# A change to a kernel

A Trainium2 kernel in Tile for eight cores. Each change is traced through the code before it is run; then its result is given, and at the end why.

## The inputs

From the reference program:

~~~python
D_MODEL = 1024
BATCH = 1
SEQ = 1024
DEPTH = 2
D_MIX = D_MODEL
N_MIXERS = 4
D_GROUP = D_MIX // N_MIXERS
MLA_HEADS = 4
MLA_Q_RANK = D_MODEL // 4
MLA_KV_RANK = D_MODEL // 8
MLA_NOPE = 64
MLA_ROPE = 32
MLA_V = D_GROUP // MLA_HEADS
ROPE_THETA = 10000.0
CONV_WIDTH = 3
CONV_CH = D_GROUP
POOL_WINDOWS = (2, 4, 8, 16)
POOL_GROUPS = len(POOL_WINDOWS)
POOL_CH = D_GROUP // POOL_GROUPS
SWA_HEADS = 4
SWA_KV_HEADS = 2
SWA_HEAD_DIM = D_GROUP // SWA_HEADS
SWA_WINDOW = 128
BLOCK = 128
D_FF = -(-8 * D_MODEL // (3 * 256)) * 256
RMS_EPS = 1e-6
IN_SPLITS = (MLA_Q_RANK, MLA_KV_RANK, MLA_ROPE,
             CONV_CH, CONV_CH, CONV_CH,
             D_GROUP,
             SWA_HEADS * SWA_HEAD_DIM,
             SWA_KV_HEADS * SWA_HEAD_DIM,
             SWA_KV_HEADS * SWA_HEAD_DIM)
D_IN = sum(IN_SPLITS)
kernel_name = "hybrid_parallel_mla_conv_pool_swa"
_drawn_inputs = setup_float32
def setup_float32(seed: int = 0) -> dict:
    key = jax.random.key(0)
    ks = jax.random.split(key, 17)
    f32 = jnp.float32
    def dense(k, shape, fan_in):
        return jax.random.normal(k, shape, f32) * fan_in ** -0.5
    def gain(k, shape):
        return 1.0 + 0.05 * jax.random.normal(k, shape, f32)
    return {
        "x": jax.random.normal(ks[0], (BATCH, SEQ, D_MODEL), f32),
        "attn_norm": gain(ks[1], (DEPTH, D_MODEL)),
        "w_in": dense(ks[2], (DEPTH, D_MODEL, D_IN), D_MODEL),
        "mla_q_norm": gain(ks[3], (DEPTH, MLA_Q_RANK)),
        "w_uq": dense(ks[4], (DEPTH, MLA_Q_RANK, MLA_HEADS * (MLA_NOPE + MLA_ROPE)), MLA_Q_RANK),
        "mla_kv_norm": gain(ks[5], (DEPTH, MLA_KV_RANK)),
        "w_ukv": dense(ks[6], (DEPTH, MLA_KV_RANK, MLA_HEADS * (MLA_NOPE + MLA_V)), MLA_KV_RANK),
        "conv_w": dense(ks[7], (DEPTH, CONV_WIDTH, CONV_CH), CONV_WIDTH),
        "pool_w": dense(ks[8], (DEPTH, POOL_GROUPS, POOL_CH, POOL_CH), POOL_CH),
        "pool_scale": gain(ks[9], (DEPTH, D_GROUP)),
        "swa_sinks": 0.5 * jax.random.normal(ks[10], (DEPTH, SWA_HEADS), f32),
        "mix_norm": gain(ks[11], (DEPTH, D_MIX)),
        "w_o": dense(ks[12], (DEPTH, D_MIX, D_MODEL), D_MIX),
        "ffn_norm": gain(ks[13], (DEPTH, D_MODEL)),
        "w_gate_up": dense(ks[14], (DEPTH, D_MODEL, 2 * D_FF), D_MODEL),
        "w_down": dense(ks[15], (DEPTH, D_FF, D_MODEL), D_FF),
        "final_norm": gain(ks[16], (D_MODEL,)),
    }
def setup_float32(seed=0):
    import zlib
    import numpy as np
    out = dict(_drawn_inputs(seed))
    spreads = {}
    factors = {'mla_q_norm': 2.682}
    for name, (base, spread) in spreads.items():
        noise = np.random.default_rng([zlib.crc32(name.encode()), seed]).standard_normal(out[name].shape)
        drawn = base * np.exp(spread * noise) if base else spread * noise
        out[name] = __import__('jax').numpy.asarray(drawn.astype(out[name].dtype))
    for name, factor in factors.items():
        out[name] = (out[name] * factor).astype(out[name].dtype)
    return out
def setup_inputs():
    return {k: jnp.asarray(v).astype(jnp.bfloat16) for k, v in setup_float32(0).items()}
~~~

## The kernel

This version passes the check below. Parts that the changes do not touch are left out, as marked.

~~~python
import math
from contextlib import ExitStack, contextmanager
import ml_dtypes
import numpy as np
import concourse.bass as bass
import concourse.replica_groups as rg
import concourse.tile as tile
from concourse import mybir
F32 = mybir.dt.float32
BF16 = mybir.dt.bfloat16
ALU = mybir.AluOpType
ACTF = mybir.ActivationFunctionType
# ... lines 13 to 16 left out
L, S, D, DIN, DFF = 2, 1024, 1024, 1952, 2816
# ... lines 18 to 23 left out
HALVES = [(0, 512), (512, 1024)]
PIECES = [(0, 512), (512, 768), (768, 1024)]
CHUNKS = [[0, 1, 2], [3, 4, 5], [6, 7, 8], [9, 10]]
HW = 516
# ... lines 28 to 34 left out
def _tables():
# ... lines 36 to 42 left out
    st = np.tile(toks.T, (4, 1)).reshape(128, 8, 128).transpose(1, 0, 2)
# ... lines 44 to 52 left out
    bias = np.zeros((8, 128, 4, 256), np.float32)
    for b in range(8):
        ok = (dist >= 0) & (dist < 128) & (b * 128 + k >= 0)
        for h in range(4):
            sl = 2.0 ** (-8.0 * (h + 1) / 4)
            bias[b, :, h] = np.where(ok, -sl * dist, NEG)
    band = np.zeros((8, 128, 2, 4, 128), np.float32)
    t = np.arange(128)[None, :]
    for b in range(8):
        for half in range(2):
            src = (np.arange(128) - (128 if half == 0 else 0))[:, None]
# ... lines 64 to 73 left out
def _route(arm, r, me=None):
    base = arm.logical - arm.logical % 8
    src = rg.logical_to_physical_core_id(arm.logical if me is None else base + me, 0)
    dst = rg.logical_to_physical_core_id(base + r, 0)
    to = rg.CoreAddress.from_physical(dst)
# ... lines 79 to 83 left out
def kernel(tc: tile.TileContext, ins: dict, outs: list) -> None:
# ... lines 85 to 87 left out
    t_mask = nc.inline_tensor(mask_np, name="t_mask")
# ... lines 89 to 93 left out
    V, A, P, T, SP = nc.vector, nc.scalar, nc.gpsimd, nc.tensor, nc.sync
    w_in, w_o, wgu, wd = ins["w_in"], ins["w_o"], ins["w_gate_up"], ins["w_down"]
    with ExitStack() as es:
        const = es.enter_context(tc.tile_pool(name="const", bufs=1))
        wpool = es.enter_context(tc.tile_pool(name="wpool", bufs=1))
        fpool = es.enter_context(tc.tile_pool(name="fpool", bufs=1))
        act = es.enter_context(tc.tile_pool(name="act", bufs=1))
        act2 = es.enter_context(tc.tile_pool(name="act2", bufs=2))
        small = es.enter_context(tc.tile_pool(name="small", bufs=4))
        ps = es.enter_context(tc.tile_pool(name="ps", bufs=2, space=bass.MemoryType.PSUM))
# ... lines 104 to 119 left out
            b = wpool.tile([128, 8, 768], BF16, name="wb")
            c = wpool.tile([128, 8, 768], BF16, name="wc", tag="wc")
# ... lines 122 to 129 left out
            w = wpool.tile([128, 8, D], BF16, name="wo", tag="wc")
# ... lines 131 to 151 left out
        wuq, wukv = [], []
        def load_up(l):
# ... lines 154 to 156 left out
            t = const.tile([128, 512], BF16, name="wukv")
            SP.dma_start(out=t[:], in_=ins["w_ukv"][l])
            wukv.append(t)
        def load_poolw(l, eng):
            for g in range(4):
                lo = (g % 2) * 64
                eng.dma_start(out=poolz[lo:lo + 64, g // 2, lo:lo + 64], in_=ins["pool_w"][l, g])
        x_bf = act.tile([128, D], BF16, name="x_bf", tag="rec0")
        SP.dma_start(out=x_bf[:], in_=ins["x"][0, :, :])
        eye = const.tile([128, 128], BF16, name="eye")
        SP.dma_start(out=eye[:], in_=t_eye[:, :])
        grow = const.tile([32, 128], BF16, name="grow")
# ... lines 169 to 171 left out
        tf = const.tile([128, 321], F32, name="tf")
        P.dma_start(out=tf[:], in_=t_f32[bass.ds(pid, 1), :, :].rearrange("o p f -> (o p) f"))
# ... lines 174 to 176 left out
        gq = const.tile([128, L, 256], BF16, name="gq")
        gkv = const.tile([128, L, 128], BF16, name="gkv")
        P.dma_start(out=gkv[:], in_=ins["mla_kv_norm"][:, :].partition_broadcast(128))
        P.dma_start(out=gq[:], in_=ins["mla_q_norm"][:, :].partition_broadcast(128))
        poolz = const.tile([128, 2, 128], BF16, name="poolz")
        V.memset(poolz[:], 0.0)
        load_up(0)
        rows = const.tile([32, 128], BF16, name="rows")
        P.dma_start(out=rows[0:12, :], in_=ins["conv_w"][:, :, :].rearrange("l w (t c) -> (l w t) c", c=128))
        P.dma_start(out=rows[12:16, :], in_=ins["pool_scale"][:, :].rearrange("l (t c) -> (l t) c", c=128))
        P.dma_start(out=rows[16:32, :], in_=ins["mix_norm"][:, :].rearrange("l (t c) -> (l t) c", c=128))
        maskt = const.tile([128, S], BF16, name="maskt")
        biast = const.tile([128, 4, 256], BF16, name="biast")
        band = const.tile([128, 2, 4, 128], BF16, name="band")
        wb, wc = load_mix(0, lambda: bulk(maskt[:], t_mask[bass.ds(pid, 1), :, :].rearrange("o p f -> (o p) f")))
        bulk(band[:], t_band[bass.ds(pid, 1), :, :].rearrange("o p (s g t) -> (o p) s g t", s=2, g=4))
# ... lines 193 to 198 stand in the diff
        ones = const.tile([128, 128], BF16, name="ones")
        V.memset(ones[:], 1.0)
        neghalf = const.tile([128, 1], F32, name="neghalf")
        V.memset(neghalf[:], -0.5)
        qrz = const.tile([128, 4, 128], BF16, name="qrz")
        qsz = const.tile([128, 4, 128], BF16, name="qsz")
        wukT = const.tile([128, 4, 128], BF16, name="wukT")
        for t in (qrz, qsz, wukT):
            V.memset(t[:], 0.0)
        par = const.tile([128, 32], F32, name="par")
        x = const.tile([128, D], F32, name="x")
        eyef = const.tile([128, 128], F32, name="eyef")
        wqr = const.tile([128, 2, 2, 128], BF16, name="wqr")
        cdiag = const.tile([128, 3, 2, 128], BF16, name="cdiag")
        def prep_qr(l):
            src = wuq[l][:].rearrange("p k (h e) -> p k h e", h=4)
            for k in range(2):
                d0 = wqr[:, k, 0, :].rearrange("p (h e) -> p h e", h=4)
                d1 = wqr[:, k, 1, :].rearrange("p (h e) -> p h e", h=4)
                P.tensor_copy(d0[:], src[:, k, :, 64:96])
                P.tensor_copy(d1[:, :, 0:16], src[:, k, :, 80:96])
                P.tensor_copy(d1[:, :, 16:32], src[:, k, :, 64:80])
        def prep_uk(l):
            pt = ps.tile([128, 2, 128], BF16, name="pt", tag="t")
            for h in range(4):
                b = (h % 2) * 64
                T.transpose(pt[b:b + 64, h // 2, :], wukv[l][:, h * 128:h * 128 + 64], eye[:])
            for h in range(4):
                b = (h % 2) * 64
                A.copy(wukT[b:b + 64, h, :], pt[b:b + 64, h // 2, :])
        def prep_conv(l):
            for w in range(3):
                for i in range(2):
                    c = l * 6 + w * 2 + i
                    P.tensor_scalar(cdiag[:, w, i, :], eye[:], par[:, c:c + 1], None, ALU.mult)
        def rstd_of(ssq, n):
            t = small.tile([128, 1], F32, name="rs_t")
            V.tensor_scalar(t[:], ssq, 1.0 / n, EPS, ALU.mult, ALU.add)
            r = small.tile([128, 1], F32, name="rs_r")
            P.tensor_tensor(r[:], t[:], neghalf[:], ALU.pow)
            return r
        def square(src, lo, hi):
            junk = act.tile([128, 512], BF16, name="junk")
            ssq = small.tile([128, 1], F32, name="ssq")
            A.activation(junk[:, 0:hi - lo], src[:, lo:hi], ACTF.Square, accum_out=ssq[:])
            return ssq
        def rms_finish(ss):
            v = small.tile([128, 1], F32, name="rs_v0")
            V.tensor_scalar(v[:], ss[0][:], 1.0 / D, EPS, ALU.mult, ALU.add)
            for i, q in enumerate(ss[1:]):
                w = small.tile([128, 1], F32, name=f"rs_v{i + 1}")
                V.scalar_tensor_tensor(w[:], q[:], 1.0 / D, v[:], ALU.mult, ALU.add)
                v = w
            r = small.tile([128, 1], F32, name="rs_r")
            P.tensor_tensor(r[:], v[:], neghalf[:], ALU.pow)
            return r, v
        def raw_T(accs, pieces, g, ready):
            xb = act.tile([128, D], BF16, name="h", tag="h")
            xT = act.tile([128, 8, 128], BF16, name="hT")
            ss, pts = [], []
            n = len(pieces)
            def evac(i):
                lo, hi = pieces[i]
                k = (hi - lo) // 128
                gc = gcol[:, g + lo // 128:g + hi // 128].unsqueeze(2).to_broadcast([128, k, 128])
                V.tensor_tensor(xT[:, lo // 128:hi // 128, :], pts[i][:, 0:k, :], gc, ALU.mult)
            def trans(i):
                lo, hi = pieces[i]
                pt = ps.tile([128, 4, 128], BF16, name="pt", tag="t")
                for k in range((hi - lo) // 128):
                    T.transpose(pt[:, k, :], xb[:, lo + k * 128:lo + (k + 1) * 128], eye[:])
# ... lines 270 to 285 stand in the diff
            if n == 2:
                evac(0)
            else:
                evac(1)
            trans(n - 1)
            evac(n - 1)
            def x_add():
                for i in range(n - 2 if n == 2 else 1, n):
                    lo, hi = pieces[i]
                    V.tensor_tensor(x[:, lo:hi], accs[i], x[:, lo:hi], ALU.add)
            return xT, ss, x_add
        def row_of(r):
            rw = act2.tile([128, 128], F32, name="rw")
            A.activation(rw[:], ones[:], ACTF.Copy, scale=r[:])
            pr = ps.tile([128, 128], F32, name="prr", tag="t")
            T.matmul(pr[:], rw[:], eyef[:], start=True, stop=True)
# ... lines 302 to 310 stand in the diff
            r, _ = rms_finish(ss)
            h = act.tile([128, D], BF16, name="h", tag="h")
            hT = act.tile([128, 8, 128], BF16, name="hT")
            V.tensor_scalar(h[:, 0:512], src[:, 0:512], r[:], None, ALU.mult)
            A.activation(h[:, 512:1024], src[:, 512:1024], ACTF.Copy, scale=r[:])
            for i in range(2):
                pt = ps.tile([128, 4, 128], BF16, name="pt", tag="t")
                for k in range(4):
                    T.transpose(pt[:, k, :], h[:, i * 512 + k * 128:i * 512 + (k + 1) * 128], eye[:])
                gc = gcol[:, g + i * 4:g + i * 4 + 4].unsqueeze(2).to_broadcast([128, 4, 128])
                V.tensor_tensor(hT[:, i * 4:i * 4 + 4, :], pt[:], gc, ALU.mult)
            return hT
# ... lines 323 to 326 left out
        def send_to(cc, dst, src, to, eight=False):
            (recv,) = cc.sems
            for arm in tc.SwitchCoreId([POOL], n=128):
                pnc, rid, m = _route(arm, to(arm.logical % 8))
                cc.remote_dma(dst, src, remote_sem=recv, pid=pnc, routing_id=rid, dma_engine_mask=_eight(m) if eight else m)
            cc.wait_inc(recv, 8 if eight else 16, acquire=[dst])
        sc = 1.0 / math.sqrt(96.0)
        gcol = const.tile([128, 32], F32, name="gcol")
        pp = ps.tile([128, 128], BF16, name="pt", tag="t")
        T.transpose(pp[:, 0:32], grow[:], eye[0:32, 0:32])
        ss = [square(x_bf, 0, 512), square(x_bf, 512, 1024)]
        A.copy(gcol[:], pp[:, 0:32])
        for l in range(L):
            def col(gi, t):
                c = 16 + l * 8 + gi * 2 + t
                return par[:, c:c + 1]
            def proj(dst, w, c0):
                for k in range(8):
                    T.matmul(dst, w[:, k, c0:c0 + 128], hT[:, k, :], start=(k == 0), stop=(k == 7))
            every = act.tile([128, 8, 384], BF16, name="every")
            with remote(every[:]) as cc:
                if l == 0:
                    hT = norm_T(x_bf, ss, 0)
                    prep_qr(0)
                else:
                    hT = xT
                    rx, vx = rms_finish(ss)
                    ev = small.tile([128, 1], F32, name="ev")
                    V.tensor_scalar(ev[:], vx[:], EPS, None, ALU.mult)
                pkv = ps.tile([128, 160], F32, name="pkv", tag="s")
                for k in range(8):
                    T.matmul(pkv[:], hT[:, k, :], wa[:, k, 256:416], start=(k == 0), stop=(k == 7))
                pcq = ps.tile([128, 256], F32, name="psb", tag="s")
                for k in range(8):
                    T.matmul(pcq[:], hT[:, k, :], wa[:, k, 0:256], start=(k == 0), stop=(k == 7))
                mine = act2.tile([128, 384], BF16, name="mine")
                junk = act.tile([128, 256], BF16, name="junk2")
                ssq = small.tile([128, 1], F32, name="ssq")
                A.activation(junk[:, 0:128], pkv[:, 0:128], ACTF.Square, accum_out=ssq[:])
                def rstd_c(q, n):
                    if l == 0:
                        return rstd_of(q, n)
                    t = small.tile([128, 1], F32, name="rs_t")
                    V.scalar_tensor_tensor(t[:], q, 1.0 / n, ev[:], ALU.mult, ALU.add)
                    r = small.tile([128, 1], F32, name="rs_r")
                    P.tensor_tensor(r[:], t[:], neghalf[:], ALU.pow)
                    return r
                r = rstd_c(ssq[:], 128)
                k1 = small.tile([128, 32], F32, name="k1")
                k2 = small.tile([128, 32], F32, name="k2")
                for o, i0, tab in ((k1[:], 128, tokC), (k2[:, 0:16], 144, tokS[:, 0:16]), (k2[:, 16:32], 128, tokS[:, 16:32])):
                    src = pkv[:, i0:i0 + tab.shape[1]]
                    if l == 0:
                        V.tensor_tensor(o, src, tab, ALU.mult)
                    else:
                        V.scalar_tensor_tensor(o, src, rx[:], tab, ALU.mult, ALU.mult)
                V.scalar_tensor_tensor(mine[:, 128:256], pkv[:, 0:128], r[:], gkv[:, l, :], ALU.mult, ALU.mult)
                krn = act.tile([128, 4, 32], BF16, name="krn")
                V.tensor_tensor(krn[:], k1[:].unsqueeze(1).to_broadcast([128, 4, 32]), k2[:].unsqueeze(1).to_broadcast([128, 4, 32]), ALU.add)
                ssq = small.tile([128, 1], F32, name="ssq")
                A.activation(junk[:], pcq[:], ACTF.Square, accum_out=ssq[:])
                ptc = ps.tile([128, 128], BF16, name="pt", tag="t")
# ... lines 389 to 404 stand in the diff
            rq = rstd_c(ssq[:], 256)
            if l == 0:
                pp = ps.tile([128, 128], BF16, name="pt", tag="t")
# ... lines 408 to 413 stand in the diff
                prep_conv(0)
                P.tensor_copy(eyef[:], eye[:])
                P.tensor_copy(x[:], x_bf[:])
            mine2 = act2.tile([128, HW], BF16, name="mine2")
            st = {}
            def p_kv():
                pv = ps.tile([128, 256], F32, name="pg", tag="g")
                proj(pv[:, 0:128], wb, 256)
                for k in range(8):
                    T.matmul(pv[:, 128:256], hT[:, k, :], wb[:, k, 384:512], start=(k == 0), stop=(k == 7))
                A.copy(mine2[:, 0:256], pv[:])
            def p_two(name, w, c0):
                t = ps.tile([128, 2, 128], F32, name="pg", tag="g")
                proj(t[:, 0, :], w, c0)
                proj(t[:, 1, :], w, c0 + 128)
                st[name] = t
            ucs = act.tile([128, 2, 128], F32, name="ucs")
            zx = act2.tile([128, 2, 130], BF16, name="zx")
            def p_up():
                pup = ps.tile([128, 256], F32, name="pu", tag="g")
                for k in range(8):
                    T.matmul(pup[:], hT[:, k, :], wc[:, k, 512:768], start=(k == 0), stop=(k == 7))
                st["up"] = pup
# ... lines 437 to 451 stand in the diff
                b = (h % 2) * 64
                for k in range(2):
                    T.matmul(pqn[b:b + 64, h // 2, :], wuq[l][:, k, h * 96:h * 96 + 64], cqT[:, k, :], start=(k == 0), stop=(k == 1))
            for m in range(2):
                for k in range(2):
                    T.matmul(pqr[:, m, :], wqr[:, k, m, :], cqT[:, k, :], start=(k == 0), stop=(k == 1))
            qn = act.tile([128, 2, 128], BF16, name="qn")
            A.copy(qn[:], pqn[:])
            q1 = act.tile([128, 128], F32, name="q1")
            q2 = act.tile([128, 128], F32, name="q2")
# ... lines 462 to 468 stand in the diff
            for h in range(4):
                sl = slice(h * 32, (h + 1) * 32)
                V.tensor_tensor(qrz[sl, h, :], q1[sl, :], q2[sl, :], ALU.add)
            qlT = act.tile([128, 4, 128], BF16, name="qlT")
# ... lines 473 to 478 stand in the diff
            def scores(h):
                s = ps.tile([128, 1024], F32, name="psb", tag="s")
                for j in range(2):
                    T.matmul(s[:, j * 512:(j + 1) * 512], qlT[:, h, :], every[:, 4 * j:4 * j + 4, 0:128], start=True, stop=False)
                    T.matmul(s[:, j * 512:(j + 1) * 512], qrz[:, h, :], every[:, 4 * j:4 * j + 4, 256:384], start=False, stop=True)
                st["s", h] = s
            def smax(h):
                sm = act2.tile([128, 1024], F32, name="sm", tag="sm")
                mx = small.tile([128, 1], F32, name="mx")
                V.tensor_tensor_reduce(sm[:], st["s", h][:], maskt[:], 1.0, -3e38, ALU.add, ALU.max, mx[:])
                nm = small.tile([128, 1], F32, name="nm")
                V.tensor_scalar(nm[:], mx[:], -sc, None, ALU.mult)
                st["m", h] = sm, nm
            def sexp(h):
                sm, nm = st["m", h]
                pr = act2.tile([128, 1024], BF16, name="pr", tag="pr")
                A.activation(pr[:], sm[:], ACTF.Exp, bias=nm[:], scale=sc, accum_out=sumA[:, h:h + 1])
                st["p", h] = pr
            def ptrans(h):
                pr = st["p", h]
                pt = ps.tile([128, 8, 128], BF16, name="pt", tag="t")
                for j in range(8):
                    T.transpose(pt[:, j, :], pr[:, j * 128:(j + 1) * 128], eye[:])
                st["t", h] = pt
            def pcopy(h):
                V.tensor_copy(PT[:, :, h, :], st["t", h][:])
            def square_ch(y, gi):
                ysq = act2.tile([128, 2, 128], BF16, name="ysq")
                P.tensor_tensor(ysq[:], y[:], y[:], ALU.mult)
                st["q", gi] = y, ysq
            def ssq_ch(gi):
                y, ysq = st["q", gi]
# ... lines 511 to 519 stand in the diff
                pss = ps.tile([128, 128], F32, name="pss", tag="t")
                T.matmul(pss[:], rw[:], eyef[:], start=True, stop=True)
                ys = act.tile([128, 2, 128], BF16, name=f"ys{gi}")
                for t in range(2):
                    V.scalar_tensor_tensor(ys[:, t, :], y[:, t, :], col(gi, t), pss[:], ALU.mult, ALU.mult)
                st["y", gi] = ys
            def qs_evac():
                pq2 = st["qs"]
                for h in range(4):
                    b, kb = (h % 2) * 64, (h // 2) * 64
                    A.activation(qsz[kb:kb + 64, h, :], pq2[b:b + 64, h // 2, :], ACTF.Copy, scale=0.125)
            def halo_send():
                A.copy(mine2[:, 260:516], st["up"][:])
                send_to(cc, hal[:], mine2[:], lambda r: (r + 1) % 8, eight=True)
                live.close()
            scores(0)
            smax(0)
            scores(1)
            sexp(0)
            smax(1)
            if l == 1:
                p_up()
                wo = load_wo(1)
                for c in (2, 3):
                    load_gu(1, c)
                    load_dn(1, c)
                halo_send()
                scores(2)
                sexp(1)
# ... lines 549 to 557 stand in the diff
                sexp(1)
                A.copy(ucs[:], st["uc"][:])
                smax(2)
                p_two("gc", wc, 0)
                z_make()
                ptrans(0)
                p_up()
                wo = load_wo(0)
                load_dn(0, 0)
                for c in (1, 2, 3):
                    load_gu(0, c)
                    load_dn(0, c)
                sexp(2)
                halo_send()
                pcopy(0)
                scores(3)
            hP = act.tile([128, 8, 128], BF16, name="hP")
# ... lines 575 to 595 stand in the diff
                T.matmul(sw[:], eye[:], biast[:, 2 * p:2 * p + 2, :], start=True, stop=False)
                for i in range(2):
                    h = 2 * p + i
# ... lines 599 to 620 stand in the diff
            for t in range(2):
                T.matmul(pm[:, t, :], poolz[:, t, :], pb[:, t, :], start=True, stop=True)
            yc = act.tile([128, 2, 128], BF16, name="yc")
# ... lines 624 to 635 stand in the diff
                for j in range(8):
# ... lines 637 to 675 stand in the diff
                for j, vv in enumerate((hal, mine2)):
                    T.matmul(pd[:, h, :], spT[:, j, h, :], vv[:, 128 + b:192 + b], start=(j == 0), stop=(j == 1))
# ... lines 678 to 700 stand in the diff
            ydT = act.tile([128, 2, 128], BF16, name="ys3")
# ... lines 702 to 711 stand in the diff
            xT, ss, x_add = raw_T(accs, HALVES, 16 + l * 8, out_proj_3)
            rx, _ = rms_finish(ss)
            x_add()
            fgu, fdn = dict(gus), dict(dns)
            aa = act.tile([128, 2, NFT, 128], BF16, name="aa", tag="PT")
            aT = [aa[:, s] for s in range(2)]
            def gate_up(c, s, mid=None):
                n = len(CHUNKS[c])
                src = xT if s == 0 else hP
                pg = ps.tile([128, 3, 128], F32, name="pg", tag="g")
                pu = ps.tile([128, 3, 128], F32, name="pu", tag="t")
                for u, dst in ((0, pg), (1, pu)):
                    for i in range(n):
                        for k in range(8):
                            T.matmul(dst[:, i, :], fgu[c][:, k, u, i * 128:(i + 1) * 128], src[:, k, :], start=(k == 0), stop=(k == 7))
                    if u == 0 and mid is not None:
                        mid()
                g, u = pg, pu
                if s == 0:
                    rb = st["rr"][:].unsqueeze(1).to_broadcast([128, n, 128])
                    g = act2.tile([128, 3, 128], F32, name="gs", tag="sm")
                    V.tensor_tensor(g[:, 0:n], pg[:, 0:n], rb, ALU.mult)
                    u = act2.tile([128, 3, 128], F32, name="us", tag="sm")
                th = act2.tile([128, 3, 128], F32, name="th", tag="pr")
                A.activation(th[:, 0:n], g[:, 0:n], ACTF.Tanh, scale=0.5)
                if s == 0:
                    V.tensor_tensor(u[:, 0:n], pu[:, 0:n], rb, ALU.mult)
                V.scalar_tensor_tensor(th[:, 0:n], th[:, 0:n], 1.0, g[:, 0:n], ALU.add, ALU.mult)
                f0 = CHUNKS[c][0]
                V.scalar_tensor_tensor(aT[s][:, f0:f0 + n, :], th[:, 0:n], 0.5, u[:, 0:n], ALU.mult, ALU.mult)
            def send_h():
                st["rr"] = row_of(rx)
                hn = normed(xT, st["rr"])
# ... lines 745 to 747 left out
            depth[0] = 2
            if l == 0:
                wa = load_wa(1)
                load_up(1)
                wb, wc = load_mix(1, lambda: None)
                load_poolw(1, SP)
                SP.dma_start(out=fing[:], in_=ins["final_norm"][:].partition_broadcast(128))
# ... lines 755 to 762 stand in the diff
                for j in range(2):
                    down(accP[j][:], 1, cs, j * 512, (j + 1) * 512)
            rec = act.tile([128, D], BF16, name="rec")
            with remote(rec[:], ring=True) as cc:
                gate_up(1, 0)
                gate_up(0, 1)
                gate_up(1, 1)
                if l == 1:
                    fall = wpool.tile([128, 8, D], BF16, name="fall", tag="wc")
                    P.memset(fall[:, 1:8, :], 0.0)
                accP = [ps.tile([128, 512], F32, name="psb", tag="s") for _ in range(2)]
# ... lines 774 to 784 left out
                for j in range(2):
                    down(accP[j][:], 1, [2, 3], j * 512, (j + 1) * 512)
                    (A.copy if j == 0 else V.tensor_copy)(snd[:, j * 512:(j + 1) * 512], accP[j][:])
                send_to(cc, rec[:], snd[:], lambda r: r ^ 1)
            if l == L - 1:
                last = ExitStack()
                fin = last.enter_context(tc.collective(replica_groups=GROUPS, shared_outs=[fall[:]], sems=2, alternate_barrier_sems=True))
# ... lines 792 to 800 stand in the diff
            ss = []
            for i, (lo, hi) in enumerate(PIECES):
                down_o(i)
                V.tensor_tensor(x[:, lo:hi], accO[i], x[:, lo:hi], ALU.add)
                ss.append(square(x, lo, hi))
        r, _ = rms_finish(ss)
        fo = act.tile([128, D], BF16, name="fo", tag="h")
        for j in range(2):
            sl = slice(j * 512, (j + 1) * 512)
            V.scalar_tensor_tensor(fo[:, sl], x[:, sl], r[:], fing[:, sl], ALU.mult, ALU.mult)
        for arm in tc.SwitchCoreId([POOL], n=128):
# ... lines 812 to 814 left out
            for j in range(2):
                sl = slice(j * 512, (j + 1) * 512)
                if me == 0:
                    n = sum(bin(_route(arm, 0, me=k)[2]).count("1") for k in range(1, 8))
                    fin.wait_inc(fin.sems[j], n, acquire=[fall[:, :, sl]])
                else:
                    pnc, rid, m = _route(arm, 0)
                    fin.remote_dma(fall[:, me, sl], fo[:, sl], remote_sem=fin.sems[j], pid=pnc, routing_id=rid, dma_engine_mask=m)
# ... lines 823 to 825 left out
        for j in range(2):
            sl = slice(j * 512, (j + 1) * 512)
            SP.dma_start(out=ov[:, 1:5, sl], in_=fall[:, 1:5, sl])
            A.dma_start(out=ov[:, 5:8, sl], in_=fall[:, 5:8, sl])
~~~

## The check

Each version is built for the chip and then run in the instruction-level simulator with its race detector on. The run must end, and the outputs must be finite and agree with the reference within bounds. A version can fail by a data race, a semaphore race, a deadlock, NaN or inf, wrong values, a read of memory that it has not written, or a refusal by the build. The simulator fills memory that was never written with NaN and refuses most reads of bytes that still belong to an earlier tile. Tile gives a tile its slot at its first write; tiles of one tag take their slots in the order in which the code first writes them, while other ready work may be reordered; a deadlock over slots is found when the kernel is built.

## Change 1, to the kernel above

~~~diff
--- before.py
+++ after.py
@@ -193,6 +193,7 @@
         bulk(biast[:], t_bias[bass.ds(pid, 1), :, :].rearrange("o p (h k) -> (o p) h k", h=4))
         sinkb = const.tile([128, L, 4], BF16, name="sinkb")
         SP.dma_start(out=sinkb[:], in_=ins["swa_sinks"][:, :].partition_broadcast(128))
+        nsinkb = const.tile([128, L, 4], F32, name="nsinkb")
         load_poolw(0, SP)
         load_gu(0, 0)
         fing = const.tile([128, D], BF16, name="fing")
@@ -270,16 +271,20 @@
                 pts.append(pt)
             ready(0)
             for i, (lo, hi) in enumerate(pieces):
+                if i == 2:
+                    ready(2, lambda: (trans(0), trans(1)))
+                    evac(0)
                 if n == 3 and i == 0:
                     V.tensor_tensor(x[:, lo:hi], accs[i], x[:, lo:hi], ALU.add)
                     A.copy(xb[:, lo:hi], x[:, lo:hi])
                 else:
                     V.tensor_tensor(xb[:, lo:hi], accs[i], x[:, lo:hi], ALU.add)
-                if i == 1:
-                    evac(0) if n == 3 else None
                 if i < n - 1:
-                    ready(i + 1)
-                    trans(i)
+                    if n == 2:
+                        ready(1)
+                        trans(0)
+                    elif i == 0:
+                        ready(1)
                 if n == 3 or i == 1:
                     for q in ((i,) if n == 3 else (0, 1)):
                         ss.append(square(xb, *pieces[q]))
@@ -302,9 +307,11 @@
             rr = act.tile([128, 128], F32, name="rr")
             A.copy(rr[:], pr[:])
             return rr
-        def normed(xT, rr):
+        def normed(xT, rr, between=()):
             h = act.tile([128, 8, 128], BF16, name="hTn")
             for i in (0, 4):
+                for f in between if i else ():
+                    f()
                 V.tensor_tensor(h[:, i:i + 4, :], xT[:, i:i + 4, :], rr[:].unsqueeze(1).to_broadcast([128, 4, 128]), ALU.mult)
             return h
         def norm_T(src, ss, g):
@@ -389,16 +396,13 @@
                 T.transpose(ptc[:], mine[:, 128:256], eye[:])
                 ptk = ps.tile([128, 128], BF16, name="pt", tag="t")
                 T.transpose(ptk[:], krn[:].rearrange("p h e -> p (h e)"), eye[:])
+                V.tensor_copy(mine[:, 0:128], ptc[:])
+                A.copy(mine[:, 256:384], ptk[:])
                 if l == 1:
                     rr = row_of(rx)
-                V.tensor_copy(mine[:, 0:128], ptc[:])
-                A.copy(mine[:, 256:384], ptk[:])
                 (recv,) = cc.sems
                 inc = cc.remote_dma_broadcast_einops(every[:], mine[:], remote_sem=recv, repeat="R p f -> S p R f")
                 cc.wait_inc(recv, inc, acquire=[every[:]])
-                if l == 1:
-                    x_add()
-                    hT = normed(xT, rr)
             hal = act.tile([128, HW], BF16, name=f"hal{l}")
             live = ExitStack()
             cc = live.enter_context(remote(hal[:], ring=True))
@@ -408,6 +412,8 @@
                 T.transpose(pp[:, 0:32], rows[:], eye[0:32, 0:32])
                 A.copy(par[:], pp[:, 0:32])
                 prep_uk(0)
+            if l == 1:
+                x_add()
             cqn = act.tile([128, 256], BF16, name="cqn")
             V.scalar_tensor_tensor(cqn[:], pcq[:], rq[:], gq[:, l, :], ALU.mult, ALU.mult)
             if l == 0:
@@ -437,15 +443,16 @@
             def z_make():
                 V.tensor_tensor(zx[:, :, 2:130], st["gc"][:], ucs[:], ALU.mult)
                 V.tensor_copy(mine2[:, 256:260].rearrange("p (t s) -> p t s", t=2), zx[:, :, 128:130])
-            p_kv()
+            if l == 0:
+                p_kv()
             pt = ps.tile([128, 2, 128], BF16, name="pt", tag="t")
             for k in range(2):
                 T.transpose(pt[:, k, :], cqn[:, k * 128:(k + 1) * 128], eye[:])
             cqT = act.tile([128, 2, 128], BF16, name="cqT")
-            V.tensor_copy(cqT[:], pt[:])
             if l == 1:
-                p_two("uc", wc, 256)
-                A.copy(ucs[:], st["uc"][:])
+                hT = normed(xT, rr, [lambda: V.tensor_copy(cqT[:], pt[:])])
+            else:
+                V.tensor_copy(cqT[:], pt[:])
             pqn = ps.tile([128, 2, 128], F32, name="pt", tag="t")
             pqr = ps.tile([128, 2, 128], F32, name="pg", tag="g")
             for h in range(4):
@@ -462,7 +469,7 @@
             V.tensor_tensor(q1[:], pqr[:, 0, :], cosT, ALU.mult)
             V.tensor_tensor(q2[:], pqr[:, 1, :], sinT, ALU.mult)
             if l == 1:
-                p_two("gc", wc, 0)
+                p_kv()
             pls = [ps.tile([128, 2, 128], F32, name="pl", tag="t"), ps.tile([128, 2, 128], F32, name="pl", tag="t")]
             for h in range(4):
                 T.matmul(pls[h // 2][:, h % 2, :], wukT[:, h, :], qn[:, h // 2, :], start=True, stop=True)
@@ -473,6 +480,9 @@
             A.copy(qlT[:, 0:2, :], pls[0][:])
             A.copy(qlT[:, 2:4, :], pls[1][:])
             if l == 1:
+                p_two("uc", wc, 256)
+                A.copy(ucs[:], st["uc"][:])
+                p_two("gc", wc, 0)
                 z_make()
             PT = act.tile([128, 8, 4, 128], BF16, name="PT", tag="PT")
             sumA = small.tile([128, 4], F32, name="sumA")
@@ -511,9 +521,11 @@
                 pss = ps.tile([128, 1], F32, name="pss", tag="t")
                 for t in range(2):
                     T.matmul(pss[:], ysq[:, t, :], ones[:, 0:1], start=(t == 0), stop=(t == 1))
-                r = rstd_of(pss[:], 256)
+                st["r", gi] = y, rstd_of(pss[:], 256)
+            def rw_ch(gi):
+                y, r = st["r", gi]
                 rw = act2.tile([128, 128], F32, name="rw")
-                P.tensor_scalar(rw[:], ones[:], r[:], None, ALU.mult)
+                A.activation(rw[:], ones[:], ACTF.Copy, scale=r[:])
                 st["r", gi] = y, rw
             def scale_ch(gi):
                 y, rw = st["r", gi]
@@ -549,9 +561,9 @@
                 smax(2)
                 ptrans(0)
                 pcopy(0)
+                scores(3)
+                sexp(2)
                 p_two("qs", wb, 0)
-                sexp(2)
-                scores(3)
             else:
                 p_two("uc", wc, 256)
                 scores(2)
@@ -575,21 +587,16 @@
             live = ExitStack()
             cc = live.enter_context(remote(hP[:], ring=True))
             smax(3)
-            ptrans(1)
             if l == 0:
                 p_two("qs", wb, 0)
             qs_evac()
+            ptrans(1)
             pcopy(1)
             sexp(3)
             ptrans(2)
             V.tensor_scalar(zx[:, :, 0:2], hal[:, 256:260].rearrange("p (t s) -> p t s", t=2), halo1, None, ALU.mult)
-            pcp = ps.tile([128, 2, 128], F32, name="pg", tag="g")
-            for g in range(4):
-                b = (g % 2) * 64
-                for i, src in enumerate((hal, mine2)):
-                    T.matmul(pcp[b:b + 64, g // 2, :], src[:, 260 + g * 64:324 + g * 64], band[:, i, g, :], start=(i == 0), stop=(i == 1))
-            pb = act.tile([128, 2, 128], BF16, name="pb")
-            A.copy(pb[:], pcp[:])
+            if l == 0:
+                V.tensor_scalar(nsinkb[:], sinkb[:], -1.0, None, ALU.mult)
             sws = []
             for p in range(2):
                 sw = ps.tile([128, 2, 256], F32, name="pg", tag="g")
@@ -599,22 +606,39 @@
                     T.matmul(sw[:, i, 0:128], qsz[:, h, :], hal[:, 0:128], start=False, stop=False)
                     T.matmul(sw[:, i, 128:256], qsz[:, h, :], mine2[:, 0:128], start=False, stop=(i == 1))
                 sws.append(sw)
-            pgb = ps.tile([128, 2, 128], F32, name="psb", tag="s")
-            proj(pgb[:, 0, :], wb, 512)
-            proj(pgb[:, 1, :], wb, 640)
-            ptrans(3)
             m4 = small.tile([128, 4], F32, name="m4")
             for p in range(2):
                 V.tensor_reduce(m4[:, 2 * p:2 * p + 2], sws[p][:], AX.X, ALU.max)
-            V.tensor_tensor(m4[:], m4[:], sinkb[:, l, :], ALU.max)
             nm4 = small.tile([128, 4], F32, name="nm4")
-            V.tensor_scalar(nm4[:], m4[:], -1.0, None, ALU.mult)
+            V.scalar_tensor_tensor(nm4[:], m4[:], -1.0, nsinkb[:, l, :], ALU.mult, ALU.min)
             es4 = small.tile([128, 4], F32, name="es4")
             V.tensor_tensor(es4[:], nm4[:], sinkb[:, l, :], ALU.add)
+            pcp = ps.tile([128, 2, 128], F32, name="pt", tag="t")
+            for g in range(4):
+                b = (g % 2) * 64
+                for i, src in enumerate((hal, mine2)):
+                    T.matmul(pcp[b:b + 64, g // 2, :], src[:, 260 + g * 64:324 + g * 64], band[:, i, g, :], start=(i == 0), stop=(i == 1))
+            pb = act.tile([128, 2, 128], BF16, name="pb")
+            A.copy(pb[:], pcp[:])
+            sp = act.tile([128, 4, 256], BF16, name="sp")
+            sm4 = small.tile([128, 4], F32, name="sm4")
+            for h in range(4):
+                A.activation(sp[:, h, :], sws[h // 2][:, h % 2, :], ACTF.Exp, bias=nm4[:, h:h + 1], accum_out=sm4[:, h:h + 1])
+            A.activation(es4[:], es4[:], ACTF.Exp)
             pcopy(2)
+            pgc = ps.tile([128, 4, 128], F32, name="psb", tag="s")
+            proj(pgc[:, 0, :], wb, 512)
+            proj(pgc[:, 1, :], wb, 640)
+            for t in range(2):
+                for w in range(3):
+                    T.matmul(pgc[:, 2 + t, :], cdiag[:, w, t, :], zx[:, t, w:w + 128], start=(w == 0), stop=(w == 2))
+            ptrans(3)
+            pcopy(3)
             gbt = act.tile([128, 2, 128], F32, name="gbt")
-            V.tensor_copy(gbt[:], pgb[:])
-            pcopy(3)
+            V.tensor_copy(gbt[:], pgc[:, 0:2, :])
+            yb = act.tile([128, 2, 128], BF16, name="yb")
+            V.tensor_tensor(yb[:], pgc[:, 2:4, :], gbt[:], ALU.mult)
+            square_ch(yb, 1)
             rcA = small.tile([128, 4], F32, name="rcA")
             V.reciprocal(rcA[:], sumA[:])
             pm = ps.tile([128, 2, 128], F32, name="pt", tag="t")
@@ -624,12 +648,6 @@
             for t in range(2):
                 c = 12 + l * 2 + t
                 A.activation(yc[:, t, :], pm[:, t, :], ACTF.Copy, scale=par[:, c:c + 1])
-            square_ch(yc, 2)
-            sp = act.tile([128, 4, 256], BF16, name="sp")
-            sm4 = small.tile([128, 4], F32, name="sm4")
-            for h in range(4):
-                A.activation(sp[:, h, :], sws[h // 2][:, h % 2, :], ACTF.Exp, bias=nm4[:, h:h + 1], accum_out=sm4[:, h:h + 1])
-            A.activation(es4[:], es4[:], ACTF.Exp)
             olT = act.tile([128, 4, 128], BF16, name="olT")
             pos = [ps.tile([128, 2, 128], F32, name="psb", tag="s") for _ in range(2)]
             def pv_pair(p):
@@ -637,39 +655,26 @@
                     T.matmul(pos[p][:], every[:, j, 128:256], PT[:, j, 2 * p:2 * p + 2, :], start=(j == 0), stop=(j == 7))
             pv_pair(0)
             pv_pair(1)
-            pcc = ps.tile([128, 2, 128], F32, name="pt", tag="t")
-            for t in range(2):
-                for w in range(3):
-                    T.matmul(pcc[:, t, :], cdiag[:, w, t, :], zx[:, t, w:w + 128], start=(w == 0), stop=(w == 2))
             V.tensor_copy(olT[:, 0:2, :], pos[0][:])
             A.copy(olT[:, 2:4, :], pos[1][:])
-            yb = act.tile([128, 2, 128], BF16, name="yb")
-            V.tensor_tensor(yb[:], pcc[:], gbt[:], ALU.mult)
-            square_ch(yb, 1)
-            ssq_ch(2)
-            pa = ps.tile([128, 4, 64], F32, name="psb", tag="s")
-            for h in range(4):
-                T.matmul(pa[:, h, :], olT[:, h, :], wukv[l][:, h * 128 + 64:h * 128 + 128], start=True, stop=True)
+            ssq_ch(1)
+            square_ch(yc, 2)
             pt = ps.tile([128, 2, 4, 128], BF16, name="pt", tag="t")
             for h in range(4):
                 for j in range(2):
                     T.transpose(pt[:, j, h, :], sp[:, h, j * 128:(j + 1) * 128], eye[:])
+            V.tensor_tensor(sm4[:], sm4[:], es4[:], ALU.add)
             spT = act.tile([128, 2, 4, 128], BF16, name="spT")
+            V.tensor_copy(spT[:], pt[:])
+            V.reciprocal(sm4[:], sm4[:])
+            pa = ps.tile([128, 4, 64], F32, name="psb", tag="s")
+            for h in range(4):
+                T.matmul(pa[:, h, :], olT[:, h, :], wukv[l][:, h * 128 + 64:h * 128 + 128], start=True, stop=True)
             ya = act.tile([128, 4, 64], BF16, name="ya")
             V.tensor_tensor(ya[:], pa[:], rcA[:].unsqueeze(2).to_broadcast([128, 4, 64]), ALU.mult)
-            V.tensor_copy(spT[:], pt[:])
+            rw_ch(1)
             ssa = small.tile([128, 1], F32, name="ssa")
             A.activation(junk[:], ya[:].rearrange("p h e -> p (h e)"), ACTF.Square, accum_out=ssa[:])
-            V.tensor_tensor(sm4[:], sm4[:], es4[:], ALU.add)
-            V.reciprocal(sm4[:], sm4[:])
-            ssq_ch(1)
-            pta = ps.tile([128, 2, 128], BF16, name="pt", tag="t")
-            for t in range(2):
-                T.transpose(pta[:, t, :], ya[:].rearrange("p h e -> p (h e)")[:, t * 128:(t + 1) * 128], eye[:])
-            yaT = act.tile([128, 2, 128], BF16, name="ys0")
-            for t in range(2):
-                A.activation(yaT[:, t, :], pta[:, t, :], ACTF.Copy, scale=col(0, t))
-            st["y", 0] = yaT
             pd = ps.tile([128, 4, 64], F32, name="pt", tag="t")
             for h in range(4):
                 b = (h // 2) * 64
@@ -678,23 +683,30 @@
             yd = act.tile([128, 4, 64], BF16, name="yd")
             V.tensor_tensor(yd[:], pd[:], sm4[:].unsqueeze(2).to_broadcast([128, 4, 64]), ALU.mult)
             ssd = small.tile([128, 1], F32, name="ssd")
-            A.activation(junk[:], yd[:].rearrange("p h e -> p (h e)"), ACTF.Square, accum_out=ssd[:])
-            scale_ch(2)
+            ydf = yd[:].rearrange("p h e -> p (h e)")
+            junkd = act.tile([128, 256], BF16, name="junkd")
+            V.tensor_tensor_reduce(junkd[:], ydf, ydf, 1.0, 0.0, ALU.mult, ALU.add, ssd[:])
             rd = rstd_of(ssd[:], 256)
+            ssq_ch(2)
             ra = rstd_of(ssa[:], 256)
+            pta = ps.tile([128, 2, 128], BF16, name="pt", tag="t")
+            for t in range(2):
+                T.transpose(pta[:, t, :], ya[:].rearrange("p h e -> p (h e)")[:, t * 128:(t + 1) * 128], eye[:])
+            yaT = act.tile([128, 2, 128], BF16, name="ys0")
+            for t in range(2):
+                A.activation(yaT[:, t, :], pta[:, t, :], ACTF.Copy, scale=col(0, t))
+            st["y", 0] = yaT
+            scale_ch(1)
             ydn = act.tile([128, 256], BF16, name="ydn")
-            V.tensor_scalar(ydn[:], yd[:].rearrange("p h e -> p (h e)"), rd[:], None, ALU.mult)
+            V.tensor_scalar(ydn[:], ydf, rd[:], None, ALU.mult)
+            rw_ch(2)
             acca = [ps.tile([128, 512], F32, name="acc", tag="g") for _ in range(2)]
             accs = [ps.tile([128, 512], F32, name="psb", tag="s")[:] for _ in range(2)]
             def out_proj(gi, first=False, last=False):
                 for a, (lo, hi) in zip(accs, HALVES):
                     for t in range(2):
                         T.matmul(a, st["y", gi][:, t, :], wo[:, 2 * gi + t, lo:hi], start=(first and t == 0), stop=(last and t == 1))
-            for j in range(2):
-                for t in range(2):
-                    T.matmul(acca[j][:], yaT[:, t, :], wo[:, t, j * 512:(j + 1) * 512], start=(t == 0), stop=(t == 1))
-            out_proj(2, first=True)
-            scale_ch(1)
+            out_proj(1, first=True)
             ptd = ps.tile([128, 2, 128], BF16, name="pt", tag="t")
             for t in range(2):
                 T.transpose(ptd[:, t, :], ydn[:, t * 128:(t + 1) * 128], eye[:])
@@ -702,10 +714,13 @@
             for t in range(2):
                 A.activation(ydT[:, t, :], ptd[:, t, :], ACTF.Copy, scale=col(3, t))
             st["y", 3] = ydT
+            scale_ch(2)
             for j in range(2):
                 sl = slice(j * 512, (j + 1) * 512)
+                for t in range(2):
+                    T.matmul(acca[j][:], yaT[:, t, :], wo[:, t, sl], start=(t == 0), stop=(t == 1))
                 V.scalar_tensor_tensor(x[:, sl], acca[j][:], ra[:], x[:, sl], ALU.mult, ALU.add)
-            out_proj(1)
+            out_proj(2)
             def out_proj_3(i):
                 if i == 0:
                     out_proj(3, last=True)
@@ -755,8 +770,10 @@
                 for c in (0, 1):
                     load_gu(1, c)
                     load_dn(1, c)
-            def down(acc, s, cs, lo, hi):
+            def down(acc, s, cs, lo, hi, mid=None):
                 for c in cs:
+                    if c == 2 and mid is not None:
+                        mid()
                     for i, ft in enumerate(CHUNKS[c]):
                         T.matmul(acc, aT[s][:, ft, :], fdn[c][:, i, lo:hi], start=(ft == 0), stop=(ft == NFT - 1))
             def down_p(cs):
@@ -792,9 +809,9 @@
             accO = [ps.tile([128, 512], F32, name="psb", tag="s")] + [ps.tile([128, 512], F32, name="acc", tag="g") for _ in range(2)]
             accO = [a[:, 0:hi - lo] for a, (lo, hi) in zip(accO, PIECES)]
             V.tensor_tensor(x[:], x[:], rec[:], ALU.add)
-            def down_o(i):
+            def down_o(i, mid=None):
                 lo, hi = PIECES[i]
-                down(accO[i], 0, [0, 1, 2, 3], lo, hi)
+                down(accO[i], 0, [0, 1, 2, 3], lo, hi, mid)
             if l == 0:
                 xT, ss, x_add = raw_T(accO, PIECES, 8, down_o)
                 continue
~~~

### Trace

1. Hunks in diff order.
 a. `nsinkb`, a new const tile, [128,2,4] F32.
 b. `raw_T`: for n=3, `ready(2, …)`, `trans` and `evac` move; tag t.
 c. `normed` takes `between`.
 d. `mine` copies go before `row_of`; `x_add` and `normed` leave the `every` block; tags t and g.
 e. l=1: `p_kv`, "uc" and "gc" move later; tag g.
 f. `ssq_ch` splits into `ssq_ch` and `rw_ch`; `rw` moves from P to A.
 g. `scores(3)`, `sexp(2)`, "qs" and `ptrans(1)` are reordered.
 h. `pcp` moves from tag g to t; `nm4` arithmetic changes; the exps move up.
 i. `pgb` and `pcc` merge into `pgc` [128,4,128], tag s.
 j. `yb` goes before `yc`; `spT`, `pa`, `pd`, `pta` are reordered; `junkd` is new and `ssd` is reduced on V.
 k. Output projection order becomes 1, 2, 3; `acca` moves into the x loop.
 l. `down` and `down_o` gain `mid`.

2. Hunks b and l, n=3, pieces (0,512), (512,768), (768,1024). `ready(0)` fills accO[0]. i=0: x and xb 0:512 are written, then `ready(1)`. i=1: xb 512:768 is written, with no further `ready`. i=2: `ready(2, lambda…)` fills accO[2] over chunks 0 and 1, runs `trans(0)` and `trans(1)` at c=2, then chunks 2 and 3. Each piece is filled once. Both transposes read xb bytes already written. Does a transpose inside accO[2]'s open group break it? accO[2] is tag g and `pt` is tag t, so they sit in different banks; the PSUM page of the Trainium skill limits the clearing of written-bits to the bank and quadrants addressed. `start=(ft == 0)` is not repeated at c=2, so the sum continues.

3. Slots there: pts[0] and pts[1] take both t slots; `trans(2)` needs pts[0] read, and `evac(0)` stands at the head of i=2, earlier. `evac(1)` follows. For n=2, `i == 2` never occurs and `ready(1)`, `trans(0)` run at i=0. `out_proj_3(i)` is called with one argument only there. The last layer calls `down_o(i)` with `mid=None`. This closes.

4. Hunk d. Is x stale, or do accO[1] and accO[2] lose their g slots, with `x_add` so late? The next g tile at l=1 is now `pqr`, since `p_kv` there is skipped by `if l == 0:`. `x_add()` stands before `cqn`, hence before `pqr`'s matmuls. It covers i=1,2, and piece 0 was added inside `raw_T`. x's next use is the `acca` update, much later. Closed by the position of `x_add()`.

5. Tag t at that spot: ptc, ptk, then prr. prr needs ptc read, and `V.tensor_copy(mine[:, 0:128], ptc[:])` now precedes `row_of`. `rx` is in `rs_r` with four slots: rx, then two `rstd_c` results, so it is not displaced before `row_of` reads it.

6. Hunks c and e. Which hT does the projection use? pkv and pcq use `hT = xT`. `hT = normed(...)` then rebinds it, and `p_kv`, uc, gc, up, qs and gb at l=1 all follow; `proj` reads hT when called. `normed` yields columns 0:4, then runs the lambda (cqT copy), then 4:8. cqT is therefore written before pqn's matmuls. At l=0 the `else` branch writes it. rr is written by `row_of` in the same layer.

7. Tag g at l=1: pqr, pv, uc, gc, up, qs, sw0, sw1, acca0, acca1. uc needs pqr read (q1, q2: earlier). gc needs pv read (`A.copy(mine2[:, 0:256]…)`: inside `p_kv`). up needs uc read (ucs). qs needs gc read (`z_make`). sw0 needs up read (`halo_send`), sw1 needs qs read (`qs_evac`). acca0 and acca1 need the four exps, which come earlier. mine2 is complete at the send: 0:256 by `p_kv`, 256:260 by `z_make`, 260:516 by `halo_send`. At l=0 qs stays before `qs_evac`. No later release is needed.

8. Hunk g. sexp(2) takes the slot of pr0, which ptrans(0) has read. sexp(3) takes pr1's slot, and `ptrans(1)` is still before it. scores(3) needs smax(1), which is earlier. smax(3) needs sexp(1). This closes.

9. Tag t from here: pt1, pt2, pcp, pt3, pm, pss1, pt(sp), pd, pss2, pta, pss(scale 1), ptd, pss(scale 2). Each finds the tile two places back already read: pcp, pcopy(1); pt3, pcopy(2), which stands before `ptrans(3)`; pm, the pb copy; pss1, pcopy(3); pt(sp), yc; pd, rstd_of of pss1; pss2, spT; pta, yd; pss(scale 1), rstd_of of pss2; ptd, yaT; pss(scale 2), ys1. All lie earlier in the code, so no slot cycle.

10. Tag s: s2, s3, pgc, pos0, pos1, pa, accs0, accs1. pgc needs smax(2); pos0 smax(3); pos1 both reads of pgc (gbt, yb), before `pv_pair`; pa the pos0 copy; accs0 the pos1 copy; accs1 `ya`. All earlier.

11. pgc: 4×128×4 bytes = 2048, one bank. Four groups run one after another, each with its own start. Does a later start spoil an earlier group? The PSUM page says bits are cleared and data is kept; each earlier group has already stopped. zx columns: 2:130 from `z_make`, 0:2 from hal just above; the reads `w:w + 128` reach 130 at most. `yb` reads one PSUM input and gbt from SBUF, so the two-PSUM-input trap does not apply.

12. Hunk h arithmetic: nm4 = min(−m4, −sink) = −max(m4, sink). nsinkb is written at l=0 before the read and kept for l=1. es4 = nm4 + sink is as before. m4 has no other printed reader. sp and sm4 are written before their transposes and sum, and es4's exp precedes the `sm4` addition.

13. Hunk f. Every `rw_ch` follows its `ssq_ch` and precedes `scale_ch`: (1) ssq after olT, rw after ya, scale after yaT; (2) ssq after rd, rw after ydn, scale after ydT. `scale=r[:]` is an F32 [128,1] operand, the form `row_of` uses. rs_r order is r1, rd, r2, ra: four slots, none displaced before use. P no longer touches rw, and P never reads PSUM here.

14. Hunk j: `V.tensor_tensor_reduce(junkd[:], ydf, ydf, 1.0, 0.0, ALU.mult, ALU.add, ssd[:])` has the argument order of `smax`; product, then sum from 0.0, into F32 ssd. Both inputs start at partition 0, so the quadrant hang on the VectorE page is out of reach. Does junkd or nsinkb overflow SBUF? Growth is 512 + 32 bytes per partition before any padding; allocations are left out, so the total cannot be formed.

15. Hunk k: accs opens with `out_proj(1, first=True)`, adds 2, and closes with `out_proj(3, last=True)`. st["y",1] and st["y",2] exist by then. acca[j] is a complete group, read by V in its own bank; yaT and ra are written before.

16. Weighing: no fault found. The riskiest move is `x_add` holding two g banks across the collective; the l=0 guard on `p_kv` and `x_add()` before `pqr` close it. What remains is unseen SBUF space. Forecast: the version passes.

Verdict before the run: it passes the check (chance of passing: 88 in 100).

### Result

The version passed the check.

## Why change 1 passed

A near version deadlocked:

~~~text
concourse.bass_interp.DeadlockException: Deadlock detected!
Tile wo_1990 (needed by I-1991, InstDMACopy from kernel.py::108) is waiting for a slot of tag 'wc' of pool 'wpool' (bufs=1); all of that tag's slots are held by wc_1143.
Tile pg_1868 (needed by I-1877, InstMatmult from kernel.py::462) is waiting for a slot of tag 'g' of pool 'ps' (bufs=2); all of that tag's slots are held by acc_1719, acc_1720.
If the tiles on a line above must be live at the same time, raise bufs= for their tag or give some of them another tag.
Core 0, ins I-1878, InstMatmult from kernel.py::462 deadlocked waiting for instruction I-1877, InstMatmult from kernel.py::462 to start in instruction I-1878
[cut]
~~~

From that version to this one:

~~~diff
--- before.py
+++ after.py
@@ -413,4 +413,6 @@
                 A.copy(par[:], pp[:, 0:32])
                 prep_uk(0)
+            if l == 1:
+                x_add()
             cqn = act.tile([128, 256], BF16, name="cqn")
             V.scalar_tensor_tensor(cqn[:], pcq[:], rq[:], gq[:, l, :], ALU.mult, ALU.mult)
@@ -479,5 +481,4 @@
             A.copy(qlT[:, 2:4, :], pls[1][:])
             if l == 1:
-                x_add()
                 p_two("uc", wc, 256)
                 A.copy(ucs[:], st["uc"][:])
~~~

The easiest place to break was tag `g` of pool `ps` (bufs=2) at the start of layer 1. `raw_T` with three pieces leaves accO[1] and accO[2], named `acc`, in both `g` slots. The only reader that finishes with them is `x_add`, whose loop covers pieces 1 and 2 for n=3.

At l=1 the first new `g` tile is `pqr`, because `p_kv` is guarded by `if l == 0:`. In this version `x_add()` stands before `cqn`, so both reads precede `pqr`'s first matmul and the slots come free.

In the near version `x_add()` stood after the `qlT` copies. It was therefore written behind `pqr` and `p_kv`'s `pv` in tag `g`, and on `V` behind the `q1` and `q2` multiplies, which read `pqr`. The message says tile pg_1868 waits for tag `g`, held by acc_1719 and acc_1720. That pg is `pqr`, the first `g` tile written there: counted from the hunk headers, line 462 of the near version is the `T.matmul` into `pqr`. The wo_1990 line on tag `wc` is likely a consequence: `wc` is still needed by projections stuck behind it.

The rule, from the slot rule under the check and the message: when all of a tag's slots are held, a tile needing one waits until one holder's last reads, so reads written before it are safe here and reads written behind it are a risk. Such a read does not always deadlock: the kernel before change 1 wrote `row_of(rx)`, whose `prr` needs `ptc`'s slot, ahead of the copy that reads `ptc`, and it passed.

On a chip. No chip run of this version is shown, and a pass in the simulator leaves that open.

The trace in hindsight. The forecast was right. Step 4 decided it: it asked whether accO[1] and accO[2] lose their `g` slots and closed it by `x_add()` standing before `pqr`'s matmuls; step 16 named the same place as the riskiest.

Step 7's g list, "pqr, pv, uc, gc, up, qs, sw0, sw1, acca0, acca1", recounts correctly for l=1.

Step 9's "ptd, yaT" is right too: two places before ptd stands pta, and the `yaT` activations, its last reads, are written before ptd.

Step 14's SBUF doubt, left open because allocations are left out, is settled for the build by the pass.

To carry over. When a change delays the last read of accumulators that hold every slot of a PSUM tag, find the next tile of that tag in written order and check that the read is written before that tile's first write.
